# A change to a kernel

A Trainium2 kernel in raw Bass. Each change is traced through the code before it is run; then its result is given, and at the end why.

## The inputs

From the reference program:

~~~python
D_MODEL = 1024
BATCH = 1
SEQ = 512
DEPTH = 1
DEC_BATCH = 8
DEC_SEQ = 4
PAST_LEN = 2048
PAGE_SIZE = 128
HEAD_DIM = 64
N_Q_HEADS = 16
N_KV_HEADS = 2
GQA_GROUP = N_Q_HEADS // N_KV_HEADS
WINDOW = 128
ROPE_THETA = 10000.0
POOL_WIDTH = D_MODEL
POOL_WINDOWS = (2, 4, 8, 16)
N_POOL_GROUPS = len(POOL_WINDOWS)
POOL_GROUP_WIDTH = POOL_WIDTH // N_POOL_GROUPS
POOL_STATE_LEN = max(POOL_WINDOWS) - 1
N_EXPERT_GROUPS = 4
EXPERTS_PER_GROUP = 8
N_EXPERTS = N_EXPERT_GROUPS * EXPERTS_PER_GROUP
TOP_K_INNER = 2
D_EXPERT = 512
MOE_BLOCK = 128
RMS_EPS = 1e-6
Q_W = N_Q_HEADS * HEAD_DIM
KV_W = N_KV_HEADS * HEAD_DIM
OFF_K = Q_W
OFF_V = OFF_K + KV_W
OFF_U = OFF_V + KV_W
OFF_GA = OFF_U + POOL_WIDTH
OFF_GP = OFF_GA + D_MODEL
IN_W = OFF_GP + D_MODEL
kernel_name = 'hybrid_swa_sink_pool_hmoe_step'
_drawn_inputs = setup_inputs
def setup_inputs(seed: int = 0) -> dict:
    key = jax.random.key(seed)
    ks = jax.random.split(key, 24)
    L = DEPTH
    C = POOL_GROUP_WIDTH
    nrm = lambda k, shape, scale: jax.random.normal(k, shape, jnp.float32) * scale
    return {
        'x_prompt': nrm(ks[0], (BATCH, SEQ, D_MODEL), 1.0),
        'x_sample': nrm(ks[1], (DEC_BATCH, DEC_SEQ, D_MODEL), 1.0),
        'cache_k': nrm(ks[2], (L, DEC_BATCH, WINDOW, N_KV_HEADS, HEAD_DIM), 1.0),
        'cache_v': nrm(ks[3], (L, DEC_BATCH, WINDOW, N_KV_HEADS, HEAD_DIM), 1.0),
        'state_pool': nrm(ks[4], (L, DEC_BATCH, POOL_STATE_LEN, POOL_WIDTH), 1.0),
        'norm_mix_g': 1.0 + nrm(ks[5], (L, D_MODEL), 0.05),
        'w_in': nrm(ks[6], (L, D_MODEL, IN_W), D_MODEL ** -0.5),
        'q_norm_g': 1.0 + nrm(ks[7], (L, HEAD_DIM), 0.05),
        'k_norm_g': 1.0 + nrm(ks[8], (L, HEAD_DIM), 0.05),
        'attn_sinks': nrm(ks[9], (L, N_Q_HEADS), 1.0),
        'w_attn_branch': nrm(ks[10], (L, Q_W, D_MODEL), Q_W ** -0.5),
        'pool_mix_w': nrm(ks[11], (L, N_POOL_GROUPS, C, C), C ** -0.5),
        'pool_scale': 1.0 + nrm(ks[12], (L, POOL_WIDTH), 0.1),
        'w_pool_branch': nrm(ks[13], (L, POOL_WIDTH, D_MODEL), POOL_WIDTH ** -0.5),
        'w_out': nrm(ks[14], (L, D_MODEL, D_MODEL), D_MODEL ** -0.5),
        'norm_ffn_g': 1.0 + nrm(ks[15], (L, D_MODEL), 0.05),
        'w_route_group': nrm(ks[16], (L, D_MODEL, N_EXPERT_GROUPS), D_MODEL ** -0.5),
        'b_route_group': nrm(ks[17], (L, N_EXPERT_GROUPS), 0.01),
        'w_route_expert': nrm(ks[18], (L, D_MODEL, N_EXPERTS), D_MODEL ** -0.5),
        'b_route_expert': nrm(ks[19], (L, N_EXPERTS), 0.01),
        'w_expert_gate': nrm(ks[20], (L, N_EXPERTS, D_MODEL, D_EXPERT), D_MODEL ** -0.5),
        'w_expert_up': nrm(ks[21], (L, N_EXPERTS, D_MODEL, D_EXPERT), D_MODEL ** -0.5),
        'w_expert_down': nrm(ks[22], (L, N_EXPERTS, D_EXPERT, D_MODEL), D_EXPERT ** -0.5),
    }
def setup_inputs(seed=0):
    import zlib
    import numpy as np
    out = dict(_drawn_inputs(seed))
    spreads = {}
    factors = {'q_norm_g': 3.873, 'attn_sinks': 4.606, 'b_route_group': 6.363, 'b_route_expert': 5.149}
    for name, (base, spread) in spreads.items():
        noise = np.random.default_rng([zlib.crc32(name.encode()), seed]).standard_normal(out[name].shape)
        drawn = base * np.exp(spread * noise) if base else spread * noise
        out[name] = __import__('jax').numpy.asarray(drawn.astype(out[name].dtype))
    for name, factor in factors.items():
        out[name] = (out[name] * factor).astype(out[name].dtype)
    return out
~~~

## The kernel

This version passes the check below. Parts that the changes do not touch are left out, as marked.

~~~python
from contextlib import ExitStack
import numpy as np
import concourse.bass as bass
from concourse import mybir
ALU = mybir.AluOpType
ACT = mybir.ActivationFunctionType
AX_X = mybir.AxisListType.X
F32 = mybir.dt.float32
BF16 = mybir.dt.bfloat16
U32 = mybir.dt.uint32
I32 = mybir.dt.int32
P = 128
D = 1024
KD = D // P
SEQ = 512
DEC_B, DEC_S = 8, 4
DEC = DEC_B * DEC_S
T = SEQ + DEC
NT = 5
ROWS = [P, P, P, P, DEC]
HALF = T // 2
PAST_LEN = 2048
HD = 64
NKV, NI = 2, 8
# ... lines 25 to 31 left out
NE = NG * EG
DE = 512
JX, JH = D // P, DE // P
C = 64
ROWS_SORTED = 2 * T
NOV = (ROWS_SORTED - 1) // C
# ... lines 38 to 43 stand in the diff
ORDER = [4, 0, 1, 2, 3]
UP = 16
USEG = UP + DEC_S
UW = UP + SEQ + DEC_B * USEG
CONST = {}
_at = 0
for _name, _n in (("ident", 128), ("cos", NT * 32), ("sin", NT * 32), ("dec_mask", 4 * 160),
# ... lines 51 to 56 left out
def constants():
# ... lines 58 to 63 left out
    for row in range(P):
        bb, s = row // 64, row % DEC_S
# ... lines 66 to 93 left out
def above(eng, sem, value):
    if isinstance(value, int) and value <= 0:
        return
    eng.wait_ge(sem, value)
def build(nc, a, o):
    with ExitStack() as ctx:
        def sb(name, shape, dt=F32):
            return ctx.enter_context(nc.sbuf_tensor(name, shape, dt))
        def sem(name):
            return ctx.enter_context(nc.semaphore(name))
# ... lines 104 to 114 left out
        r_bias = sb("r_bias", [P, NG + NE])
        stat = sb("stat", [P, 3, NT])
# ... lines 117 to 123 stand in the diff
                return v
            names = "abcd"[:len(shape)]
            return v.rearrange(f"p ({' '.join(names)}) -> p {' '.join(names)}", **dict(zip(names, shape)))
        def area(at, *shape):
            n = int(np.prod(shape))
            assert at + n <= ARENA
            return split(arena[:, at:at + n], shape)
        hT = area(0, KD, T)
        kT = area(48768, T)
        win_sum = [area(49312 + s * UW, UW) for s in range(2)]
        hU = area(7616, KD, T)
        mixedT = area(7616, KD, T)
        pooledT = area(15232, KD, T)
        gp = merged = pooledT
        qT = area(19584, KD, T)
        attnT = qT
        uT = area(27200, KD, UW)
# ... lines 141 to 160 left out
        ones_f = area(14400, P)
# ... lines 162 to 172 left out
        x_dec = const[:, CONST["cos"][0]:CONST["cos"][0] + D]
        SPLITS = 44160
        split_rows = split(area(SPLITS, 3 * 3 * D // 2).bitcast(BF16), (3, 3, D))
        split_dec = area(SPLITS + 3 * 3 * D // 2, D // 2).bitcast(BF16)
        last_rows = area(49280, D)
# ... lines 178 to 183 left out
        dec_x2T = area(51328, KD, DEC)
        SCRATCH, SCRATCH_END = 52352, 52608
# ... lines 186 to 191 stand in the diff
        y_rows = [area(50304, D)[64 * s:64 * s + C, :] for s in range(2)]
        xT = [area(13888 + s * 512, JX, C) for s in range(2)]
# ... lines 194 to 208 left out
        list_i = sb("list_i", [C, NE], U32)
# ... lines 210 to 214 left out
        ps = ctx.enter_context(nc.psum_tensor("ps", [P, 8, 512], F32))
# ... lines 216 to 221 stand in the diff
        g_in = sem("g_in")
# ... lines 223 to 229 stand in the diff
        kv_rest = sem("kv_rest")
# ... lines 231 to 254 left out
        c22_taken = sem("c22_taken")
# ... lines 256 to 262 stand in the diff
        dve_own = sem("dve_own")
# ... lines 264 to 309 left out
        dec_written = sem("dec_written")
        half_moved = [sem(f"half_moved{b}") for b in range(4)]
        last_written = sem("last_written")
        item_ready = sem("item_ready")
        chunk_in = [sem(f"chunk_in{s}") for s in range(N_CHUNK)]
        last_up = [sem(f"last_up{j}") for j in range(JX // 2)]
# ... lines 316 to 318 left out
        lower_ready = sem("lower_ready")
# ... lines 320 to 325 stand in the diff
        ga_used = sem("ga_used")
# ... lines 327 to 345 left out
        def kind(n):
# ... lines 347 to 389 left out
        def take_probsT(eng, copy, k):
            eng.wait_ge(pT_ready, k + 1)
            above(eng, o_ready, turns[k][0])
            copy(probsT[k % 4], ps[:, 4 - 4 * (k % 2), :]).then_inc(pT_taken[k % 2], 1)
# ... lines 394 to 415 left out
        LAST = 2 * NT - 2
        def x_half(h):
            return last_rows[:, h // LAST * 512:(h // LAST + 1) * 512] if h % 4 == 0 else x_halves[(h - 1) % 4]
        def half_cols(v, h):
            j, c = half_of(h)
            t = ORDER[j]
            return v[t * P:(t + 1) * P, c * 512:(c + 1) * 512]
        SPLIT_HALVES = [h for h in range(LAST) if h == 0 or h % 4]
        def high_words(v):
            return v.bitcast(BF16).rearrange("p (n two) -> p two n", two=2)[:, 1, :]
        def split_parts(h):
            j, c = half_of(h)
            if h == 0:
                own = slice(0, DEC)
                return [(x_dec[own, cols], rest[DEC * n:DEC * (n + 1), :], split_dec[own, cols], split_dec[DEC:2 * DEC, cols],
# ... lines 431 to 436 stand in the diff
        def up_no(e, h):
# ... lines 438 to 443 left out
        def w_up(n):
            return area(CHUNK_AT[n % N_CHUNK], JX // 2, 2, DE)
        def w_down(n):
            return area(CHUNK_AT[n % N_CHUNK], JH, D)
        PIECES = 4
# ... lines 449 to 452 left out
        def piece(n, q):
            rows = area(CHUNK_AT[n % N_CHUNK], PIECES, 4096 // PIECES)[:, q]
            part, e = chunk_of[n]
            if part < 2:
                return rows, a["w_gu"][expert_at(e), part][:, q].rearrange("p u n -> p (u n)")
# ... lines 458 to 466 stand in the diff
            def k_major(v):
# ... lines 468 to 484 left out
            sp.dma_start(x_first[3], a["x"][3 * P:SEQ, :]).then_inc(x_in[3], 16)
            for q in range(4):
                sp.dma_start(x_first[4][DEC * q:DEC * (q + 1), :], a["x"][SEQ:, :]).then_inc(x_in[4], 16)
# ... lines 488 to 500 left out
            sp.dma_start(uT[:, :, UP + SEQ:], a["state_T"]).then_inc(state_in, 16)
# ... lines 502 to 524 left out
            sp.dma_start(x_dec[0:DEC, :], a["x"][SEQ:, :]).then_inc(x_dec_in, 16)
            for h in range(1, 5):
                sp.dma_start(x_half(h), half_cols(a["x"], h)).then_inc(half_in[h - 1], 16)
            sp.dma_start(x_half(LAST), half_cols(a["x"], LAST)).then_inc(last_half_in, 16)
            def load_chunk(n):
                part, e = chunk_of[n]
                if part < 2:
                    sp.dma_start(w_up(n), a["w_gu"][expert_at(e), part]).then_inc(chunk_in[n % N_CHUNK], 16)
# ... lines 533 to 538 left out
            sp.wait_ge(out_ready, half_no(NT - 1, 0) + 1)
            load_chunk(EARLY)
# ... lines 541 to 546 stand in the diff
                part, e = chunk_of[n - N_CHUNK]
                if in_pieces(n):
                    for q in range(PIECES):
                        if q < PIECES - 1:
                            sp.wait_ge(first_pieces, part * (PIECES - 1) + q + 1)
                        else:
                            sp.wait_ge((ga_used, gu_ready)[part], 1)
                        rows, source = piece(n, q)
                        sp.dma_start(rows, source).then_inc(chunk_in[n % N_CHUNK], 16)
                    continue
                sp.wait_ge((ga_used, gu_ready, dn_ready)[part], e + 1)
                if n == up_no(NE - 1, 1):
                    for j in range(JX // 2):
# ... lines 560 to 568 left out
            with sp.If(n_item > 0):
                with sp.Fori(0, n_item) as i:
                    expert = sp.value_load(item_i[0:1, bass.ds(i, 1)], min_val=0, max_val=NE - 1)
                    for h in range(2):
                        sp.dma_start(w_up(h), a["w_gu"][bass.ds(expert, 1), h].squeeze(0)).then_inc(chunk_in[h], 16)
                    sp.dma_start(w_down(2), a["w_ed"][bass.ds(expert, 1)].squeeze(0)).then_inc(chunk_in[2], 16)
# ... lines 575 to 577 left out
                sp.wait_ge(y_out[s], 16 * (NE // 2))
        @block.gpsimd
# ... lines 580 to 591 stand in the diff
            pool.dma_start(o["us"], a["state"][:, DEC_S:, :]).then_inc(nu_out, 16)
            pool.wait_ge(rot_ready, NT)
# ... lines 594 to 596 left out
            pool.dma_start(o["ks"][:, WIN - DEC_S:, :], k_rows[0:DEC, 4, :]).then_inc(kv_out, 16)
            pool.dma_start(o["vs"][:, WIN - DEC_S:, :], v_rows[0:DEC, 4, :]).then_inc(kv_out, 16)
            pool.wait_ge(ssq_ready, NT)
            pool.memset(uT[:, :, 0:UP], 0.0).then_inc(zeros_set, 1)
            pool.wait_ge(c12_act, 4)
# ... lines 602 to 617 stand in the diff
                    pool.wait_ge(rest_ready, h)
                    pool.dma_start(x_half(h + 3), half_cols(a["x"], h + 3)).then_inc(half_moved[h - 2], 16)
            def add_y(index, s):
                pool.indirect_dma_start(
# ... lines 622 to 633 stand in the diff
                add_y(list_i[:, e:e + 1], e % 2)
            pool.wait_ge(item_ready, 1)
# ... lines 636 to 648 left out
        def _(act):
            def copy(out, in_):
                return act.activation(out, in_, ACT.Copy)
            act.wait_ge(zeros_set, 1)
# ... lines 653 to 660 left out
            for n in range(3 * NT):
                u, t = n // NT, tile_of[n]
                r, s, bank = ROWS[t], n % 2, 4 + n % 4
# ... lines 664 to 668 left out
                above(act, rot_ready, n - 1)
                parts = 1 if t < NT - 1 else 2 if u == 0 else 4
                m = w // parts
                for q in range(parts):
                    ins = act.activation(z_sq[s][0:r, q * m:(q + 1) * m], ps[q * r:(q + 1) * r, bank, 0:m], ACT.Square,
                                         scale=stat[q * r:(q + 1) * r, 2, t:t + 1])
                ins.then_inc(z_sq_ready, 1)
# ... lines 676 to 682 stand in the diff
                                       scale=stat[rows, 2, t:t + 1])
                for q in range(parts):
                    ins = act.activation(z_raw[s][0:r, q * m:(q + 1) * m], ps[q * r:(q + 1) * r, bank, 0:m], ACT.Copy,
# ... lines 686 to 690 left out
            def keep_p1(n):
                act.wait_ge(prod_ready, done[(n, "1")])
                above(act, c21_taken, min(n - 1, 12))
                above(act, unit_merged, n - 1 - 12)
                copy(kept[n % 2][0], ps[:, banks(n)[0], 0:HALF]).then_inc(p1_kept, 1)
            def keep_u2(n):
                act.wait_ge(prod_ready, done[(n, "6")])
                copy(kept[n % 2][1], ps[:, banks(n)[0], 0:HALF]).then_inc(u2_kept, 1)
            def keep_u4(n):
# ... lines 700 to 702 left out
                copy(kept[n % 2][0], ps[:, banks(n)[0], 0:HALF]).then_inc(u4_kept, 1)
            def take_c12(n):
                m, bank = tiles_of(n)[0], banks(n)[0]
                act.wait_ge(prod_ready, done[(n, "3")])
                if kind(n) == U:
# ... lines 708 to 710 left out
                    copy(split(uT[:, m, UP + SEQ:], (DEC_B, USEG))[:, :, UP:],
                         split(ps[:, bank, SEQ - HALF:HALF], (DEC_B, DEC_S))).then_inc(c12_act, 1)
# ... lines 713 to 720 left out
                copy(out, ps[:, bank, 0:HALF]).then_inc(c12_act, 1)
# ... lines 722 to 744 left out
            def take_heads(i):
                act.wait_ge(o_ready, i + 1)
                if i == DECODE:
                    out = attnT[:, :, SEQ:].rearrange("p i (b s) -> p b i s", s=DEC_S)
                    copy(out, split(ps[:, 5, 0:256], (DEC_B, NI, DEC_S))).then_inc(o_taken, 1)
                    return
                b, g = group(i)[0:2]
                copy(attnT[:, 4 * g:4 * g + 4, b * P:(b + 1) * P], split(ps[:, 5, :], (4, P))).then_inc(o_taken, 1)
# ... lines 753 to 800 left out
            def gate_a(m):
                act.wait_ge(c12_act, 8)
                act.wait_ge(c21_taken, 8)
                act.activation(uT[:, m, 0:T], uT[:, m, 0:T], ACT.Sigmoid).then_inc(sig_ga, 1)
# ... lines 805 to 839 left out
            def take_turned(h):
                act.wait_ge(turned, h + 1)
                above(act, logit_ready, h - 1)
                if h == 0:
                    copy(dec_x2T, split(ps[:, 4, 0:KD * DEC], (KD, DEC))).then_inc(x2T_taken, 1)
                    return
                copy(x2T[(h - 1) % 2], split(ps[:, 4, :], (4, P))).then_inc(x2T_taken, 1)
# ... lines 847 to 870 left out
            def take_hidT(e, s):
                act.wait_ge(hidT_ready, e + 1)
                copy(hidT[s], split(ps[:, 4, s * JH * C:(s + 1) * JH * C], (JH, C))).then_inc(hidT_taken, 1)
            def do_silu(e, s, scale):
                act.wait_ge(gu_ready, e + 1)
                if isinstance(e, int) and e == 0:
# ... lines 877 to 880 left out
            def take_y(e, s, turn):
                act.wait_ge(dn_ready, e + 1)
# ... lines 883 to 898 stand in the diff
                s = e % 2
                take_hidT(e - 1, 1 - s)
                if e == NE - 1:
# ... lines 902 to 908 stand in the diff
            act.wait_ge(item_ready, 1)
            n_item = act.value_load(n_item_i[0:1, 0:1], min_val=0, max_val=NOV)
# ... lines 911 to 917 stand in the diff
        @block.vector
        def _(dve):
            own = [0]
            def link(ins):
                own[0] += 1
                ins.then_inc(dve_own, 1)
                dve.wait_ge(dve_own, own[0])
# ... lines 925 to 964 left out
                dve.tensor_copy(before_bf, cc("before"))
# ... lines 966 to 1055 left out
            def take_c11(n):
# ... lines 1057 to 1060 left out
                if kind(n) == U:
                    tt(uT[:, m, UP:UP + HALF], y, p1, ALU.add).then_inc(c11_taken, 1)
                elif kind(n) == GA:
                    dve.wait_ge(nu_out, 16 * 3)
                    dve.wait_ge(pooled_ready, m + 2)
                    tt(uT[:, m, 0:HALF], y, p1, ALU.add).then_inc(c11_taken, 1)
# ... lines 1067 to 1081 left out
            def take_c22(n):
# ... lines 1083 to 1086 left out
                if kind(n) == U:
# ... lines 1088 to 1090 left out
                    tt(split(uT[:, m, UP + SEQ:], (DEC_B, USEG))[:, :, UP:], split(xx[:, SEQ - HALF:], (DEC_B, DEC_S)),
                       split(y[:, SEQ - HALF:], (DEC_B, DEC_S)), ALU.add).then_inc(c22_taken, 1)
                elif kind(n) == GA:
                    tt(uT[:, m, HALF:T], xx, y, ALU.add).then_inc(c22_taken, 1)
# ... lines 1095 to 1100 left out
            def take_c12(n):
                m, bank, p1 = tiles_of(n)[0], banks(n)[0], kept[n % 2][0]
# ... lines 1103 to 1109 left out
                tt(p1, uT[:, m, HALF:T], value, ALU.mult).then_inc(c12_dve, 1)
                dve.wait_ge(c12_dve, n - 11)
                tt(merged[:, m, HALF:], gp[:, m, HALF:], p1, ALU.add)
            def take_c21(n):
# ... lines 1114 to 1117 left out
                if kind(n) == U:
                    tt(uT[:, m, UP:UP + HALF], y, u2, ALU.add).then_inc(c21_taken, 1)
                elif kind(n) == GA:
                    tt(uT[:, m, 0:HALF], y, u2, ALU.add).then_inc(c21_taken, 1)
# ... lines 1122 to 1127 left out
            def pool_block(m):
# ... lines 1129 to 1148 left out
                tt(out[:, 0:16], out[:, 0:16], u[:, UP:UP + 16], ALU.subtract).then_inc(pooled_ready, 1)
# ... lines 1150 to 1167 left out
            def normalise(i, v):
# ... lines 1169 to 1175 left out
                s, w, cols = (i + 1) % 2, group(i)[2], slice(4 * v, 4 * v + 4)
# ... lines 1177 to 1187 left out
            dve.wait_ge(z_ready, 3 * NT)
# ... lines 1189 to 1195 stand in the diff
                    ts(mixedT[:, m, HALF:], ps[:, 7, 0:HALF], p_scale[:, m:m + 1], None, ALU.mult).then_inc(mix_taken[1], 1)
            for i in range(N_GROUP):
# ... lines 1198 to 1201 left out
                if n is None:
# ... lines 1203 to 1208 left out
                if n is None:
# ... lines 1210 to 1253 left out
            def add_out(j, c):
# ... lines 1255 to 1257 left out
                if h == 0:
                    dve.wait_ge(x_dec_in, 16)
                    for q, cols in enumerate(slice(at, at + D // 4) for at in range(0, D, D // 4)):
                        ins = tt(x_dec[0:r, cols], ps[DEC * q:DEC * (q + 1), 0, 0:D // 4], x_dec[0:r, cols], ALU.add)
                else:
                    if h < 5:
                        dve.wait_ge(half_in[h - 1], 16)
# ... lines 1265 to 1271 stand in the diff
                k = SPLIT_HALVES.index(h)
                dve.wait_ge(x2_ready, h + 1)
                above(dve, parts_taken, k)
# ... lines 1275 to 1281 left out
            def half_mean(j):
# ... lines 1283 to 1285 left out
                ts(half_ms[0:r, t:t + 1], ssq[0:r, 0, t:t + 1], 1.0 / D, EPS, ALU.mult, ALU.add).then_inc(half_ms_ready, 1)
# ... lines 1287 to 1332 left out
            def first_hots(j):
                out = hot[:, :, j, :] if j < NT - 1 else hot_last
                tt(out, across(cc("place"), 2), over(mark[:, j, 0:2], C), ALU.is_equal).then_inc(hot_ready, 1)
            def one_hots(s, marks):
# ... lines 1337 to 1344 stand in the diff
                r = ROWS[t]
# ... lines 1346 to 1349 left out
                if j == 0:
                    for n in range(1, 3):
                        ins = dve.tensor_copy(mark[n * DEC:(n + 1) * DEC, 0, :], mark[0:DEC, 0, :])
# ... lines 1353 to 1401 left out
            def take_x(e, s):
                dve.wait_ge(xe_ready, e + 1)
                tt(xT[s], split(ps[:, x_bank(s), :], (JX, C)), over(g_ffn[:], C), ALU.mult).then_inc(xe_taken, 1)
# ... lines 1405 to 1408 left out
            def take_y(e, s, turn):
                dve.wait_ge(dn_ready, e + 1)
                above(dve, y_out[s], 16 * turn)
                dve.sem_inc(passed, 1)
                dve.tensor_copy(y_rows[s][0:C, 0:512], ps[0:C, 6 + s, :]).then_inc(y_taken[0], 1)
            def column(table, e):
# ... lines 1415 to 1422 stand in the diff
                if not last:
                    take_x(e + 1, 1 - s)
                if not last and (not isinstance(e, int) or e > 0):
# ... lines 1426 to 1445 left out
            def last_items():
# ... lines 1447 to 1461 left out
                link(tt(item[:, 1, :], item[:, 1, :], steps, ALU.mult))
# ... lines 1463 to 1469 stand in the diff
            dve.wait_ge(gexp_ready, 1)
# ... lines 1471 to 1476 left out
            link(tt(w_second, w_first, e_exp, ALU.mult))
# ... lines 1478 to 1485 stand in the diff
            dve.wait_ge(weights_listed, 1)
# ... lines 1487 to 1491 left out
            base_written(dve)
# ... lines 1493 to 1542 left out
        def _(pe):
            mm, transpose = pe.matmul, pe.transpose
            def rotT(n):
# ... lines 1546 to 1551 left out
                if u == 0:
                    transpose(ps[:, n % 2, 0:r], k_rows[0:r, t, :], ident[0:r, 0:r]).then_inc(rotT_ready, 1)
# ... lines 1554 to 1563 left out
            for n in range(3 * NT):
                u, t = n // NT, tile_of[n]
                r, w, bank = ROWS[t], (256 if u == 0 else 512), 4 + n % 4
# ... lines 1567 to 1572 left out
                above(pe, z_taken, n - 3)
                if t == NT - 1:
                    ins = quarters_product(bank, hU, slot(u, KD, w), w // 4)
                else:
                    for k in range(KD):
# ... lines 1578 to 1580 left out
                        ins = mm(ps[0:r, bank, 0:w], hU[:, k, t * P:t * P + r], slot(u, KD, w)[:, k, :],
# ... lines 1582 to 1584 left out
                    rotT(n - 2)
                if n % NT == NT - 1:
# ... lines 1587 to 1593 stand in the diff
                        ins = mm(ps[:, 2 + j // 4, (j % 4) * P:(j % 4) * P + m], ones_f[0:m, :], r_diag[0:m, j * P:j * P + m],
                                 start=True, stop=True)
# ... lines 1596 to 1598 left out
            def product(n, q):
                (x_bank, y_bank), e, last = banks(n), entry(n), before_it(n)
                left, right = FACTORS[q]
                if q == "1":
# ... lines 1603 to 1609 left out
                    elif last is None:
                        pe.wait_ge(s_taken, first_half[N_GROUP])
                        pe.wait_ge(o_taken, N_GROUP)
                    elif kind(last) < POOL:
                        pe.wait_ge(c12_act, last + 1)
                    else:
                        pe.wait_ge(c12_dve, last - 11)
                    if n == 16:
                        pe.wait_ge(o_taken, N_GROUP)
                elif q == "2":
                    if n == 0:
                        pe.wait_ge(z_taken, 3 * NT)
                    elif last is not None:
                        pe.wait_ge(c21_taken, last + 1)
                elif q == "6":
                    pe.wait_ge(p1_kept, n + 1)
                    pe.wait_ge(sums_ready, 4 * n + 4)
                    pe.wait_ge(tsum_ready, (4, 4, 4, 8, 12)[kind(n)])
# ... lines 1628 to 1656 left out
            def scores(i):
# ... lines 1658 to 1660 left out
                if i == DECODE:
                    pe.wait_ge(cache_in, 32)
                    pe.wait_ge(own_keys, 1)
                    for v in range(NKV):
                        rows = slice(64 * v, 64 * v + 64)
# ... lines 1666 to 1673 left out
                for j in range(4):
                    for v in range(NKV):
                        rows = slice(64 * v, 64 * v + 64)
# ... lines 1677 to 1679 left out
            def probsT_turn(k):
# ... lines 1681 to 1686 left out
                for j in range(4):
                    if i == DECODE:
                        rows = d_probs[:, 2 * kb + j // 2, (j % 2) * P:(j % 2 + 1) * P]
                    else:
                        rows = split(probs[(i + 1) % 2][:, 0:8 * w], (NKV, 4, w))[:, v, j, kb * P:(kb + 1) * P]
                    ins = transpose(ps[:, 4 - 4 * (k % 2), j * P:(j + 1) * P], rows, ident)
                ins.then_inc(pT_ready, 1)
            def mixed_values(i):
                above(pe, o_taken, i)
                if i == DECODE:
                    for g in range(4):
# ... lines 1698 to 1700 left out
                        for v in range(NKV):
                            rows = slice(64 * v, 64 * v + 64)
# ... lines 1703 to 1711 left out
                for kb in range(len(tiles)):
                    for v in range(NKV):
                        k, rows = first_turn[i] + v * len(tiles) + kb, slice(64 * v, 64 * v + 64)
# ... lines 1715 to 1783 left out
            def turn(h):
# ... lines 1785 to 1793 left out
            def route(h):
# ... lines 1795 to 1807 left out
                for k in ks:
                    rows = dec_x2T[:, k, :] if h == 0 else x2T[(h - 1) % 2][:, k % 4, :]
# ... lines 1810 to 1846 left out
            def select(s, js, bank=0):
                for j in js:
                    t = ORDER[j]
                    for j, n in SELECT[j]:
                        r = 3 * DEC if j == 0 else P
                        rows = split_dec if j == 0 else split_rows[:, t, n, :] if j < NT - 1 else last_rows
                        places = hot[:, s, j, :] if j < NT - 1 else hot_last[:, s, :]
                        for c in range(2):
# ... lines 1855 to 1863 stand in the diff
            route(2 * NT - 2)
            tile_list(NT - 2)
            pe.wait_ge(hot_ready, NT - 1)
            pe.wait_ge(parts_taken, len(SPLIT_HALVES))
            pe.wait_ge(lower_ready, len(SPLIT_HALVES))
            pe.wait_ge(ssq2_ready, LAST + 1)
# ... lines 1870 to 1872 left out
            pe.wait_ge(hot_ready, NT)
            select(0, (NT - 1,)).then_inc(picked, 1)
# ... lines 1875 to 1881 left out
                ins.then_inc(list_ready, 1)
# ... lines 1883 to 1894 stand in the diff
                    pieces = h == 1 and isinstance(e, int) and e == NE - 1
# ... lines 1896 to 1898 left out
                    for jj in range(JX // 2):
                        if pieces:
                            pe.wait_ge(last_up[jj], 16)
                        j = h * (JX // 2) + jj
                        mm(ps[0:C, 2 + s, :], xT[s][:, j, :], w[:, jj, 1, :], start=j == 0, stop=j == JX - 1)
                        ins = mm(ps[64:64 + C, 2 + s, :], xT[s][:, j, :], w[:, jj, 0, :], start=j == 0, stop=j == JX - 1)
                        if isinstance(e, int) and e == 0 and jj < PIECES - 1:
                            ins.then_inc(first_pieces, 1)
                    ins.then_inc(used, 1)
            def turn_hid(e, s):
                before_transposing(hid_ready, e + 1)
                rows, own = split(hid, (JH, P)), slice(0, C)
                for j in range(JH):
                    ins = transpose(ps[:, 4, (s * JH + j) * C:(s * JH + j + 1) * C], rows[:, j, :], ident[own, own])
                ins.then_inc(hidT_ready, 1)
            def down(e, s, n, more, between=None):
                pieces = isinstance(e, int) and e == NE - 1
# ... lines 1916 to 1918 left out
                for q in range(2):
# ... lines 1920 to 1943 stand in the diff
            ins.then_inc(count_ready, 1)
            down(0, 0, down_no(0), 0, 2)
            for e in range(2, NE):
                s = e % 2
                turn_hid(e - 1, 1 - s)
                if e == NE - 1:
# ... lines 1950 to 1956 stand in the diff
            filled = -(-3 * NE // N_CHUNK)
# ... lines 1958 to 1960 left out
            with pe.If(n_item > 0):
# ... lines 1962 to 1969 stand in the diff
def kernel(x_prompt, x_sample, cache_k, cache_v, state_pool, norm_mix_g, w_in, q_norm_g, k_norm_g, attn_sinks,
# ... lines 1971 to 1976 left out
    by_column = [w_cols[:, :, U_OFF:GA_OFF], w_cols[:, :, GA_OFF:GP_OFF], w_cols[:, :, GP_OFF:],
                 f(w_pool_branch)[0].reshape(KD, P, D).transpose(1, 0, 2),
                 f(w_attn_branch)[0].reshape(NKV, NI, HD, D).transpose(0, 2, 1, 3).reshape(P, KD, D)]
    arrays = {
        "x": np.concatenate([f(x_prompt).reshape(SEQ, D), f(x_sample).reshape(DEC, D)]),
        "cache_k": f(cache_k).reshape(DEC_B, WIN, P), "cache_v": f(cache_v).reshape(DEC_B, WIN, P),
        "cache_kT": f(cache_k).reshape(DEC_B, WIN, P).transpose(2, 0, 1),
        "state": f(state_pool).reshape(DEC_B, PAST_U, D),
        "state_T": np.pad(f(state_pool).reshape(DEC_B, PAST_U, KD, P).transpose(3, 2, 0, 1),
                          ((0, 0), (0, 0), (0, 0), (1, DEC_S))).reshape(P, KD, DEC_B * USEG),
# ... lines 1987 to 1998 left out
        "w_gu": np.stack([f(w_expert_up)[0].reshape(NE, 2, JX // 2, P, DE), f(w_expert_gate)[0].reshape(NE, 2, JX // 2, P, DE)],
                         axis=4).transpose(0, 1, 3, 2, 4, 5),
# ... lines 2001 to 2022 left out
~~~

## The check

Each version is built for the chip and then run in the instruction-level simulator with its race detector on. The run must end, and the outputs must be finite and agree with the reference within bounds. A version can fail by a data race, a semaphore race, a deadlock, NaN or inf, wrong values, a read of memory that it has not written, or a refusal by the build. The simulator fills memory that was never written with NaN and refuses most reads of bytes that still belong to an earlier tile.

## Change 1, to the kernel above

~~~diff
--- before.py
+++ after.py
@@ -38,6 +38,7 @@
 NOBODY = 1024
 N_CHUNK = 10
 BIAS = 4096
+GATHERED = range(2, 9)
 UNROLL = 10
 MASKED = -1.0e30
 NEVER = -3.0e38
@@ -117,7 +118,7 @@
         z_stat = sb("z_stat", [P, 2, 3, 8])
         a_stat = sb("a_stat", [P, 2, 4, 8])
         d_stat = sb("d_stat", [P, 4, 4])
-        ARENA = 53152
+        ARENA = 54016
         arena = sb("arena", [P, ARENA])
         def split(v, shape):
             if len(shape) == 1:
@@ -186,6 +187,7 @@
         hot = split(area(52608, 2 * (NT - 1) * C // 2).bitcast(BF16), (2, NT - 1, C))
         hot_last = area(52864, 2, C)
         mark_tmp = area(52992, NT, NE)
+        x_rows = [area(52992, D)[64 * s:64 * s + C, :] for s in range(2)]
         CHUNK_AT = [8192] + [19584 + 4096 * c for c in range(6)] + [0, 4096, 15488]
         EARLY = 7
         x_picked = [area(51328 + 512 * s, 512) for s in range(2)]
@@ -216,6 +218,7 @@
         def cc(name, *shape):
             at, n = CONST[name]
             return split(const[:, at:at + n], shape or (n,))
+        x2_rows = nc.dram_tensor("x2_rows", (T, D), F32, kind="Internal").ap()
         ident = cc("ident")
         before_bf, ones_bf = (cbf[:, n * P:(n + 1) * P] for n in range(2))
         ident_in = sem("ident_in")
@@ -223,7 +226,6 @@
         xT_in = [sem(f"xT_in{t}") for t in range(NT)]
         xT_rest = sem("xT_rest")
         hT_first = sem("hT_first")
-        ones_set = sem("ones_set")
         rstd_ready = sem("rstd_ready")
         diag_ready = sem("diag_ready")
         rb_ready = sem("rb_ready")
@@ -256,7 +258,6 @@
         unit_merged = sem("unit_merged")
         sig_ga = sem("sig_ga")
         sig_gp = sem("sig_gp")
-        u_dec_copied = sem("u_dec_copied")
         w_used = sem("w_used")
         zeros_set = sem("zeros_set")
         act_own = sem("act_own")
@@ -320,6 +321,7 @@
         hot_ready = sem("hot_ready")
         picked = sem("picked")
         x_staged = sem("x_staged")
+        x_full = [sem(f"x_full{s}") for s in range(2)]
         item_own = sem("item_own")
         xe_ready = sem("xe_ready")
         xe_taken = sem("xe_taken")
@@ -431,6 +433,10 @@
                          split_dec[2 * DEC:3 * DEC, cols]) for n, cols in enumerate((slice(0, 512), slice(512, D)))]
             upper, middle, lower = (split_rows[:, ORDER[j], n, c * 512:(c + 1) * 512] for n in range(3))
             return [(x_half(h), rest, upper, middle, lower)]
+        SELECTED = [e for e in range(NE) if e not in GATHERED]
+        N_SELECTED = len(SELECTED)
+        def turn_of(e):
+            return SELECTED.index(e) if isinstance(e, int) else e - len(GATHERED)
         SELECT = [[(0, 0)]] + [[(j, n) for n in range(3)] for j in range(1, NT - 1)] + [[(NT - 1, 0)]]
         def x_bank(s):
             return (1, 5)[s]
@@ -458,9 +464,9 @@
             return rows, a["w_ed"][expert_at(e)][:, q]
         def base_written(eng):
             for b in range(4):
-                eng.wait_ge(half_moved[b], 48 if b < 3 else 16)
-            eng.wait_ge(last_written, 16)
-            eng.wait_ge(dec_written, 16)
+                eng.wait_ge(half_moved[b], 80 if b < 3 else 32)
+            eng.wait_ge(last_written, 32)
+            eng.wait_ge(dec_written, 32)
         block = ctx.enter_context(nc.Block())
         @block.sync
         def _(sp):
@@ -541,6 +547,7 @@
             sp.wait_ge(out_ready, LAST + 1)
             load_chunk(EARLY + 1)
             sp.wait_ge(x2_ready, LAST + 1)
+            sp.dma_start(half_cols(x2_rows, LAST), x_half(LAST)).then_inc(last_written, 16)
             sp.dma_start(half_cols(o["y"], LAST), x_half(LAST)).then_inc(last_written, 16)
             load_chunk(N_CHUNK - 1)
             for n in range(N_CHUNK, 3 * NE):
@@ -580,12 +587,11 @@
         def _(pool):
             pool.memset(eps[:], EPS).then_inc(zeros_set, 1)
             pool.wait_ge(zeros_set, 1)
-            pool.memset(ones_f, 1.0).then_inc(ones_set, 1)
-            pool.wait_ge(ones_set, 1)
+            pool.memset(ones_f, 1.0).then_inc(zeros_set, 1)
             for q in range(1, 4):
-                pool.wait_ge(zeros_set, q)
+                pool.wait_ge(zeros_set, q + 1)
                 pool.memset(v_rows[32 * q:32 * q + 32, 4, :], 0.0).then_inc(zeros_set, 1)
-            pool.wait_ge(zeros_set, 4)
+            pool.wait_ge(zeros_set, 5)
             pool.wait_ge(z_ready, NT)
             pool.dma_start(o["ks"][:, 0:WIN - DEC_S, :], a["cache_k"][:, DEC_S:, :]).then_inc(kv_out, 16)
             pool.dma_start(o["vs"][:, 0:WIN - DEC_S, :], a["cache_v"][:, DEC_S:, :]).then_inc(kv_out, 16)
@@ -602,16 +608,18 @@
             pool.wait_ge(c21_taken, 4)
             pool.dma_start(o["up_T"], uT[:, :, UP + SEQ - UP:UP + SEQ]).then_inc(nu_out, 16)
             pool.tensor_copy(split(u_decT.rearrange("p k n -> p (k n)"), (KD, DEC_B, DEC_S)),
-                             uT[:, :, UP + SEQ:].rearrange("p k (b u) -> p k b u", b=DEC_B)[:, :, :, UP:]).then_inc(u_dec_copied, 1)
-            pool.wait_ge(u_dec_copied, 1)
+                             uT[:, :, UP + SEQ:].rearrange("p k (b u) -> p k b u", b=DEC_B)[:, :, :, UP:]).then_inc(zeros_set, 1)
+            pool.wait_ge(zeros_set, 7)
             pool.dma_start(o["us_T"], u_decT).then_inc(nu_out, 16)
             pool.wait_ge(x2_ready, 1)
+            pool.dma_start(x2_rows[SEQ:, :], x_dec[0:DEC, :]).then_inc(dec_written, 16)
             pool.dma_start(o["y"][SEQ:, :], x_dec[0:DEC, :]).then_inc(dec_written, 16)
             for h in range(1, LAST):
                 pool.wait_ge(x2_ready, h + 1)
+                pool.dma_start(half_cols(x2_rows, h), x_half(h)).then_inc(half_moved[(h - 1) % 4], 16)
                 pool.dma_start(half_cols(o["y"], h), x_half(h)).then_inc(half_moved[(h - 1) % 4], 16)
                 if 1 < h < 5:
-                    pool.wait_ge(half_moved[h - 2], 16)
+                    pool.wait_ge(half_moved[h - 2], 32)
                     pool.wait_ge(turned, h)
                     pool.wait_ge(ssq2_ready, h)
                     pool.wait_ge(parts_taken, h)
@@ -622,12 +630,19 @@
                     out=o["y"], out_offset=bass.IndirectOffsetOnAxis(ap=index, axis=0),
                     in_=y_rows[s][0:C, :], in_offset=None, compute_op=ALU.add,
                     bounds_check=T - 1, oob_is_err=False).then_inc(y_out[s], 16)
-            pool.wait_ge(dec_written, 16)
-            for bb in range(4):
-                pool.wait_ge(half_moved[bb], 48 if bb < 3 else 16)
-            pool.wait_ge(last_written, 16)
+            def gather_x(e):
+                pool.indirect_dma_start(
+                    out=x_rows[e % 2][0:C, :], out_offset=None, in_=x2_rows,
+                    in_offset=bass.IndirectOffsetOnAxis(ap=list_i[:, e:e + 1], axis=0),
+                    bounds_check=T - 1, oob_is_err=False).then_inc(x_full[e % 2], 16)
+            base_written(pool)
             pool.wait_ge(rows_listed, 1)
+            for e in GATHERED[0:2]:
+                gather_x(e)
             for e in range(NE):
+                if e + 4 in GATHERED[2:]:
+                    pool.wait_ge(xe_ready, e + 3)
+                    gather_x(e + 4)
                 for q in range(2):
                     pool.wait_ge(y_taken[q], e + 1)
                 above(pool, y_out[(e + 1) % 2], 16 * ((e + 1) // 2))
@@ -676,7 +691,7 @@
                 if u == 0 and t < NT - 1:
                     act.activation(v_rows[:, t, :], ps[:, bank, P:2 * P], ACT.Copy, scale=stat[:, 2, t:t + 1])
                 elif u == 0:
-                    act.wait_ge(zeros_set, 4)
+                    act.wait_ge(zeros_set, 5)
                     for v in range(NKV):
                         rows = slice(64 + 32 * v, 96 + 32 * v)
                         act.activation(v_rows[0:r, t, HD * v:HD * (v + 1)], ps[rows, bank, 0:HD], ACT.Copy,
@@ -883,16 +898,20 @@
                 above(act, y_out[s], 16 * turn)
                 act.sem_inc(passed, 1)
                 copy(y_rows[s][0:C, 512:1024], ps[64:64 + C, 6 + s, :]).then_inc(y_taken[1], 1)
-            def stage_x(e, s, bank=0):
-                act.wait_ge(picked, e + 1)
-                above(act, xe_ready, e - 1)
-                copy(x_picked[s], ps[:, bank, :]).then_inc(x_staged, 1)
+            def stage_x(turn, free, bank=0, s=None):
+                act.wait_ge(picked, turn + 1)
+                above(act, xe_ready, free)
+                copy(x_picked[turn % 2 if s is None else s], ps[:, bank, :]).then_inc(x_staged, 1)
+            def stage(e):
+                turn = SELECTED.index(e)
+                stage_x(turn, SELECTED[turn - 2] + 1)
             stage_x(0, 0)
-            stage_x(1, 1, 3)
+            stage_x(1, 0, 3)
             do_silu(0, 0, root_of(0))
             take_hidT(0, 0)
             do_silu(1, 1, root_of(1))
-            stage_x(2, 0)
+            if 2 in SELECTED:
+                stage(2)
             base_written(act)
             take_y(0, 0, 0)
             for e in range(2, NE):
@@ -902,7 +921,8 @@
                     take_y(e - 1, 1 - s, (e - 1) // 2)
                 do_silu(e, s, root_of(e))
                 if e + 1 < NE:
-                    stage_x(e + 1, 1 - s)
+                    if e + 1 in SELECTED:
+                        stage(e + 1)
                     take_y(e - 1, 1 - s, (e - 1) // 2)
             take_hidT(NE - 1, 1)
             take_y(NE - 1, 1, NE // 2 - 1)
@@ -911,7 +931,7 @@
             with act.If(n_item > 0):
                 with act.Fori(0, n_item) as i:
                     act.wait_ge(rows_listed, i + 2)
-                    stage_x(i + NE, 0)
+                    stage_x(i + N_SELECTED, i + NE, s=0)
                     do_silu(i + NE, 0, item_list_w[0:C, 1:2])
                     take_hidT(i + NE, 0)
                     take_y(i + NE, 0, i + NE // 2)
@@ -1189,7 +1209,7 @@
             dve.wait_ge(rotT_taken, NT)
             dve.tensor_copy(kcT[:, :, P:], kT[:, SEQ:].unsqueeze(1).to_broadcast((P, DEC_B, DEC))).then_inc(own_keys, 1)
             dve.wait_ge(state_in, 16)
-            dve.wait_ge(zeros_set, 5)
+            dve.wait_ge(zeros_set, 6)
             def take_mixes(*ms):
                 for m in ms:
                     dve.wait_ge(mix_ready, 2 * m + 2)
@@ -1265,7 +1285,7 @@
                     elif h == LAST:
                         dve.wait_ge(last_half_in, 16)
                     else:
-                        dve.wait_ge(half_moved[(h - 1) % 4], 32)
+                        dve.wait_ge(half_moved[(h - 1) % 4], 48)
                     ins = tt(x_half(h), ps[:, out_bank(h), :], x_half(h), ALU.add)
                 ins.then_inc(x2_ready, 1)
             def split_half(h):
@@ -1337,8 +1357,8 @@
                 tt(hot[:, s], across(cc("place"), NT - 1), marks[:, 0:NT - 1].to_broadcast((P, NT - 1, C)), ALU.is_equal)
                 tt(hot_last[:, s:s + 1, :], across(cc("place"), 1), marks[:, NT - 1:].to_broadcast((P, 1, C)), ALU.is_equal)\
                     .then_inc(hot_ready, 1)
-            def hot_places(e, s):
-                dve.wait_ge(picked, e - 1)
+            def hot_places(e, turn, s):
+                dve.wait_ge(picked, turn - 1)
                 one_hots(s, mark[:, :, e:e + 1] if isinstance(e, int) else mark[:, :, bass.ds(e, 1)])
             def hits(j):
                 t = ORDER[j]
@@ -1415,8 +1435,8 @@
                 return table[0:C, 0, e:e + 1] if isinstance(e, int) else table[0:C, 0, bass.ds(e, 1)]
             def step(e, k, half, last=False):
                 s = k % 2
-                if not last and (not isinstance(e, int) or e > 1):
-                    hot_places(e + 1, 1 - s)
+                if not last and (not isinstance(e, int) or e + 1 in SELECTED):
+                    hot_places(e + 1, turn_of(e + 1), (k + 1 - len(GATHERED)) % 2 if not isinstance(e, int) else turn_of(e + 1) % 2)
                 if last:
                     take_y(e - 1, 1 - s, half - (1 - s))
                 hidden(e, s, column(list_w, e))
@@ -1463,7 +1483,7 @@
                 link(dve.tensor_copy(item_i[:], item[:, 0, :]))
                 link(dve.tensor_reduce(total, more, AX_X, ALU.add))
                 dve.tensor_copy(n_item_i[:], total).then_inc(item_ready, 1)
-            dve.wait_ge(half_moved[0], 48)
+            dve.wait_ge(half_moved[0], 80)
             take_x(0, 0)
             dve.wait_ge(list_ready, 1)
             ts(list_i[:], ps[0:C, 5, 0:NE], float(NOBODY), None, ALU.add).then_inc(rows_listed, 1)
@@ -1478,8 +1498,9 @@
             for c, w in enumerate((w_first, w_second)):
                 ins = tt(pick[:, c, :, 1, :], pick[:, c, :, 1, :], over(w, NE), ALU.mult)
             ins.then_inc(hit_ready, 1)
-            hot_places(2, 0)
-            dve.wait_ge(half_moved[1], 48)
+            if 2 in SELECTED:
+                hot_places(2, 2, 0)
+            dve.wait_ge(half_moved[1], 80)
             take_x(1, 1)
             dve.wait_ge(list_ready, 2)
             dve.tensor_copy(list_w[:], split(ps[0:C, 4, 0:2 * NE], (2, NE))).then_inc(weights_listed, 1)
@@ -1587,7 +1608,7 @@
                     pe.wait_ge(z_ready, n + 1)
                     pe.sem_inc(w_used, 1)
                 if n == NT + 1:
-                    pe.wait_ge(ones_set, 1)
+                    pe.wait_ge(zeros_set, 2)
                     pe.wait_ge(diag_ready, 1)
                     for j in range(NT):
                         m = ROWS[j]
@@ -1855,9 +1876,9 @@
                             ins = mm(ps[64 * c:64 * c + C, bank, :], places[0:r], rows[0:r, c * 512:(c + 1) * 512],
                                      start=j == 0, stop=j == NT - 1)
                 return ins
-            def select_rows(e, s):
-                pe.wait_ge(hot_ready, e + NT - 1)
-                pe.wait_ge(x_staged, e)
+            def select_rows(turn, s):
+                pe.wait_ge(hot_ready, turn + NT - 1)
+                pe.wait_ge(x_staged, turn)
                 select(s, range(NT)).then_inc(picked, 1)
             turn(2 * NT - 2)
             tile_ranks(NT - 2)
@@ -1883,12 +1904,22 @@
             def before_transposing(sem, value):
                 pe.wait_ge(sem, value)
                 pe.sem_inc(passed, 1)
-            def turn_x(e, s):
-                before_transposing(x_staged, e + 1)
-                rows = x_picked[s]
+            def turn_x(s, turn, part):
+                before_transposing(x_staged, turn + 1)
                 for j in range(JX // 2):
-                    ins = transpose(split(ps[:, x_bank(s), :], (2, JX // 2, C))[:, :, j, :], rows[:, j * P:(j + 1) * P], ident)
+                    ins = transpose(split(ps[:, x_bank(s), :], (2, JX // 2, C))[:, :, j, :], x_picked[part][:, j * P:(j + 1) * P], ident)
                 ins.then_inc(xe_ready, 1)
+            def turn_gathered(e, s):
+                pe.wait_ge(x_full[s], 16 * ((e - GATHERED[0]) // 2 + 1))
+                rows, own = split(x_rows[s], (JX, P)), slice(64 * s, 64 * s + C)
+                for j in range(JX):
+                    ins = transpose(ps[:, x_bank(s), j * C:(j + 1) * C], rows[:, j, :], ident[own, own])
+                ins.then_inc(xe_ready, 1)
+            def turn_rows(e):
+                if e in GATHERED:
+                    turn_gathered(e, e % 2)
+                else:
+                    turn_x(e % 2, SELECTED.index(e), SELECTED.index(e) % 2)
             def gate_up(e, s, n, more):
                 pe.wait_ge(xe_taken, e + 1)
                 for h, used in enumerate((ga_used, gu_ready)):
@@ -1920,24 +1951,25 @@
                     above(pe, y_taken[q], e - 1)
                 for j in range(JH):
                     if between is not None and j == JH // 2:
-                        turn_x(between, between % 2)
+                        turn_rows(between)
                     if pieces:
                         pe.wait_ge(last_down[j], 16)
                     for q in range(2):
                         ins = mm(ps[64 * q:64 * q + C, 6 + s, :], hidT[s][:, j, :], w_down(n)[:, j, 512 * q:512 * q + 512],
                                  start=j == 0, stop=j == JH - 1)
                 ins.then_inc(dn_ready, 1)
-            turn_x(0, 0)
+            turn_rows(0)
             select(1, (NT - 1,), 3).then_inc(picked, 1)
             tile_list(NT - 1)
             gate_up(0, 0, up_no(0, 0), (0, 0))
             pe.wait_ge(rows_listed, 1)
-            turn_x(1, 1)
+            turn_rows(1)
             pe.wait_ge(hit_ready, NT + 1)
             list_rows(ps[0:C, 4, 0:2 * NE], 1, 2)
             gate_up(1, 1, up_no(1, 0), (0, 0))
             turn_hid(0, 0)
-            select_rows(2, 0)
+            if 2 in SELECTED:
+                select_rows(2, 0)
             for t in range(NT):
                 r = ROWS[t]
                 ins = mm(ps[:, 7, 256:256 + NE], ones_bf[0:r, :], one_hot_bf[0:r, t, :], start=t == 0, stop=t == NT - 1)
@@ -1950,7 +1982,8 @@
                     down(e - 1, 1 - s, down_no(e - 1), 0)
                 gate_up(e, s, up_no(e, 0), (0, 0))
                 if e < NE - 1:
-                    select_rows(e + 1, 1 - s)
+                    if e + 1 in SELECTED:
+                        select_rows(SELECTED.index(e + 1), SELECTED.index(e + 1) % 2)
                     down(e - 1, 1 - s, down_no(e - 1), 0, e + 1)
             turn_hid(NE - 1, 1)
             down(NE - 1, 1, down_no(NE - 1), 0)
@@ -1962,8 +1995,8 @@
                 with pe.Fori(0, n_item) as i:
                     pe.wait_ge(hit_ready, i + (NT + 2))
                     list_rows(ps[0:C, 0, 0:3 * NE], 0, 3)
-                    select_rows(i + NE, 0)
-                    turn_x(i + NE, 0)
+                    select_rows(i + N_SELECTED, 0)
+                    turn_x(0, i + N_SELECTED, 0)
                     gate_up(i + NE, 0, 0, [i * 16 + 16 * (filled + PIECES - 1)] * 2)
                     turn_hid(i + NE, 0)
                     down(i + NE, 0, 2, i * 16 + 16 * filled)
~~~

### Trace

1. The hunks, in order.
- `GATHERED = range(2, 9)`: seven experts, 2 to 8.
- `ARENA` grows from 53152 to 54016; new `x_rows` at 52992, beside `mark_tmp`.
- New DRAM tensor `x2_rows` (T, D).
- `ones_set` and `u_dec_copied` go; `zeros_set` takes their counts. `x_full[2]` is new.
- `SELECTED`, `turn_of`; `base_written` uses 80/32, 32, 32.
- SP and Pool write each half to `x2_rows` and to `y`.
- Pool gains `gather_x`.
- ACT `stage_x` and `stage` count by turn.
- DVE: `zeros_set` 6, `half_moved` 48 and 80, `hot_places` by turn.
- PE: `select_rows` by turn, `turn_x`, `turn_gathered`, `turn_rows`, item loop by `N_SELECTED`.

2. Space. The arena grows by 864 words, 3456 bytes per partition, to 216064 bytes. The other tensors are partly left out, so the total cannot be formed. `x_rows` spans 52992 to 54016, exactly the end, so the assertion `at + n <= ARENA` holds.

3. `zeros_set`. eps gives 1 and ones_f gives 2. The memsets for q=1,2,3 wait 2,3,4 and give 3,4,5. The uT memset gives 6 and the copy gives 7. PE waits 2 for `ones_f`, ACT waits 5 for `v_rows`, DVE waits 6 for uT's zeros, and Pool waits 7 before `us_T`. Could the copy's increment meet DVE's 6? Pool reaches the copy only after `c21_taken` 4, which DVE produces after its wait. The chain matches.

4. `half_moved`. LAST = 8. Bank 0 serves h=1 and h=5: 32 for the first half, 16 for the reload at h=2 (`x_half(5)`), 32 for the second, which makes 80. Bank 1 (h=2,6) and bank 2 (h=3,7) also reach 80; bank 3 (h=4) reaches 32. The reload waits 32, so both reads of the buffer have landed; DVE waits 48 before adding into the reloaded half. `last_written` and `dec_written` receive two DMAs each, 32. Every wait asks for the full sum, as the Trainium skill's page "DMA: Bandwidth & Descriptors" requires before data counts as landed. Pool calls `base_written(pool)` before any gather, so all of `x2_rows` is written by then.

5. Turns. `SELECTED` = 0, 1, 9 to 31, so `N_SELECTED` = 25 and expert e ≥ 9 has turn e-7. `turn_of` for a register e subtracts 7, which agrees. `stage(9)`: turn 2, free = 1. `stage(11)`: turn 4, free = 10, the transpose of expert 9, slot 0's last reader. `stage(31)`: turn 24, slot 0. Item 0 has turn 25 and free 32, which covers that transpose. `select_rows` turn 2 waits `hot_ready` 6 and `x_staged` 2; DVE makes the sixth hot set in `step(8)`, after `picked` 1. The loop that passes a register e into `step` is left out, so whether it begins past 8 is not decided here.

6. Gather order. Experts 2 and 3 are gathered after `rows_listed` 1. At e=0 Pool waits `xe_ready` 3, meaning expert 2 is transposed, then gathers 4 into slot 0. At e=1 it waits 4 and gathers 5; at e=4 it waits 7 and gathers 8. PE waits `x_full[s]` at 16 (experts 2, 3), 32 (4, 5), 48 (6, 7), 64 (8). Could Pool's wait block the additions that PE needs? At e=4, `xe_ready` 7 comes inside `down(4)`, which needs `y_taken` 3; `take_y(2)` needs `y_out[0]` 16, from `add_y(0)`, already issued. No cycle.

7. Operands of `turn_gathered`. Slot 1 lies on partitions 64 to 127 and `own` picks the same partitions of `ident`. Each transpose is 64 by 128 into 64 columns; eight fill 512 fp32, one bank (1 or 5). Bank 1 is free for expert 2 because `gate_up(0)` waited `xe_taken` 1; bank 5 for expert 3 because `gate_up(1)` waited `xe_taken` 2. The bank layout equals the one `take_x` reads. `passed` is no longer incremented here, while the data wait remains.

8. `mark_tmp` shares words 52992 to 53151 with `x_rows`. Its users are left out, and `rows_listed` is raised by DVE after the list product. Nothing printed shows a later use.

9. Who writes all 64 rows of `x_rows` before PE reads them? `list_i` is `ps[0:C, 5, 0:NE]` plus `NOBODY`. A place without a token has a sum of 0, hence index 1024. The gather has `bounds_check=T - 1`, that is 543, with `oob_is_err=False`. The same device in `add_y` relies on such an index moving nothing. So for an empty place the gather leaves the destination row alone.

10. Are there empty places in experts 2 to 8? There are 544 tokens with two experts each, 1088 entries over 32 experts, 34 on average against C = 64. All of the first gathered experts would need 64 tokens for the slots to be full. Expert 2's list therefore ends well before place 63 in all likelihood.

11. Does anything fill those rows beforehand? The diff has no memset or copy of `x_rows`. Words 53152 to 54015 lie past the old arena's end, so no older view reaches them. They hold the simulator's NaN. The selected path differed here: with an all-zero one-hot column, the matmul produced finite zeros for an empty place.

12. What does the read do? `turn_gathered` transposes `rows[:, j, :]`, all 64 partitions. For j=0 columns 0 to 127 may hold old marks, but from column 160 on an empty row is NaN. The skill's "TensorE: Matmul & The Clock Gate" gives the transpose as `in.T @ identity`; taken as products, NaN times 0 spoils every column. Even taken as a pure move, NaN reaches that place's column of ps, `xT`, gate and up products, and `hid`; its list weight of 0 does not remove it. In the pure-move case `add_y` would drop the row, so the output might stay finite, but NaN is on the way.

13. Weighing. The semaphore counts and slot reuse close on the printed lines. The remaining fault is met on any schedule at expert 2: unwritten rows of `x_rows` enter the transpose. The filled NaN should show as NaN downstream; a report of an unwritten read is the neighbouring form. A pass would need out-of-range rows to be written by the gather, or NaN confined to dropped rows to be tolerated. The forecast is NaN.

Verdict before the run: it produces NaN or inf (chance of passing: 27 in 100).

### Result

The version produced NaN or inf.

~~~text
NonfiniteError: ps has 34816 nan elements, 53.125%
~~~

## Trying a fix

Steps 9 to 12 found this. The 65536 elements of ps are one bank, 128 by 512; 34816 is 34 empty places times 1024 columns. The repair must give every place finite data. A gather index held below T, apart from list_i, does so; add_y keeps NOBODY.

~~~diff
--- before.py
+++ after.py
@@ -210,4 +210,5 @@
         item_rank = sb("item_rank", [P, 2, NT])
         list_i = sb("list_i", [C, NE], U32)
+        list_x = sb("list_x", [C, len(GATHERED)], U32)
         list_w = sb("list_w", [C, 2, NE])
         item_tmp = sb("item_tmp", [C, NE])
@@ -634,5 +635,5 @@
                 pool.indirect_dma_start(
                     out=x_rows[e % 2][0:C, :], out_offset=None, in_=x2_rows,
-                    in_offset=bass.IndirectOffsetOnAxis(ap=list_i[:, e:e + 1], axis=0),
+                    in_offset=bass.IndirectOffsetOnAxis(ap=list_x[:, e - GATHERED[0]:e - GATHERED[0] + 1], axis=0),
                     bounds_check=T - 1, oob_is_err=False).then_inc(x_full[e % 2], 16)
             base_written(pool)
@@ -1487,4 +1488,5 @@
             take_x(0, 0)
             dve.wait_ge(list_ready, 1)
+            ts(list_x[:], ps[0:C, 5, GATHERED[0]:GATHERED[-1] + 1], float(NOBODY), float(T - 1), ALU.add, ALU.min)
             ts(list_i[:], ps[0:C, 5, 0:NE], float(NOBODY), None, ALU.add).then_inc(rows_listed, 1)
             dve.wait_ge(gexp_ready, 1)
~~~

Every gather now writes all 64 rows: an empty place reads token row 543, its list weight is 0, and add_y still drops it at index 1024. list_x is written on DVE just before the list_i write that raises rows_listed. It costs 28 bytes per partition, against an SBUF total not fully printed. A later fault in the turn counts or the left-out DVE loop could have been hidden. A pass is more likely than not. Chance of passing: 77 in 100.

The patched version passed the check.

The pass confirms that the patch cures the fault: each gathered row gets written by an in-range index. It also shows that `list_x` fits and that the turn counts, whose DVE loop is left out, hold in the simulator; the patched version was not run on a chip. No part of the change and no overlap is given up. The cost is one tensor and one DVE instruction. The item loop still selects by matmul and needs no such mend.

## Why change 1 failed

The deciding rule is that an index past `bounds_check` with `oob_is_err=False` gives its destination row no data. It follows from the code and from the count in the message; the run of the patched version does not test it, since no gather index is out of range there. Before the change, the sum over an all-zero one-hot column protected these places, because it wrote zeros.

Chip: not run. Leftover bytes could be any pattern. Places stay separate if the transpose only moves values, and `add_y` then drops the empty ones. If it works as products, in the form `out = in.T @ identity`, a leftover NaN in one place could spoil the listed places too. Which of the two a chip would show is not decided here.

The trace in hindsight. The forecast was right. Steps 9 to 11 decided it, and they hold: index 1024 moves nothing, about 34 tokens per expert leave places empty, and nothing printed fills `x_rows`. The count leaves 30 listed tokens, in line with step 10.

Step 12 left two doubts. Its reading that "NaN times 0 spoils every column" does not hold in the simulator, since only 53.125% is NaN. Its "may hold old marks" finds no support either: 160 finite columns would leave 864 NaN per place, a finite first block alone 896, and 34816 is a multiple of neither. The lines that write `mark_tmp` are left out, so the count does not decide whether those words held no marks or whether the simulator fills a skipped row with NaN instead of leaving it alone, as step 9 has it. Either way the skipped rows got no data.

Step 2 could not form the space total; the build accepted it, and it accepted the 28 bytes more of the patched version. Step 8 rests on left-out users of `mark_tmp`, and step 5 left the register loop open; the patched version passed with both as they were.

To carry over. When a one-hot matmul selection is replaced by an indirect gather that skips out-of-range indices, check what the skipped destination rows hold before a full-tile read, since the matmul had written zeros there.
